# A change to a kernel

A Trainium2 kernel in raw Bass. Each change is traced through the code before it is run; then its result is given, and at the end why.

## The inputs

From the reference program:

~~~python
D_MODEL = 1024
BATCH = 1
SEQ = 1024
DEPTH = 1
CHUNK = 64
HEAD_DIM = 64
SB_HEADS = D_MODEL // 4 // HEAD_DIM
SB_WIDTH = SB_HEADS * HEAD_DIM
SB_BLOCK = 128
LRU_WIDTH = D_MODEL // 2
LRU_BLOCKS = 8
LRU_BLOCK_DIM = LRU_WIDTH // LRU_BLOCKS
LRU_C = 8.0
CONV_WIDTH = 4
SWA_HEADS = D_MODEL // 4 // HEAD_DIM
SWA_KV_HEADS = 2
SWA_GROUP = SWA_HEADS // SWA_KV_HEADS
SWA_WIDTH = SWA_HEADS * HEAD_DIM
SWA_KV_WIDTH = SWA_KV_HEADS * HEAD_DIM
WINDOW = 128
WINDOW_CHUNKS = WINDOW // CHUNK
REL_BUCKETS = 32
REL_MAX_DIST = 128
D_MIX = SB_WIDTH + LRU_WIDTH + SWA_WIDTH
D_IN = 3 * SB_WIDTH + 2 * LRU_WIDTH + SWA_WIDTH + 2 * SWA_KV_WIDTH
D_FF = 4 * D_MODEL
EPS = 1e-6
NEG_INF = -1e30
kernel_name = "hymba_style_sb_rglru_swa_encoder"
_drawn_inputs = setup_inputs
def setup_inputs(seed: int = 0) -> dict:
    key = jax.random.key(seed)
    ks = jax.random.split(key, 20)
    f32 = jnp.float32
    L = DEPTH
    def nrm(k, shape, scale):
        return jax.random.normal(k, shape, f32) * scale
    def gain(k, shape):
        return 1.0 + 0.05 * jax.random.normal(k, shape, f32)
    a0 = jax.random.uniform(ks[10], (L, LRU_WIDTH), f32, 0.9, 0.999)
    return {
        "x": jax.random.normal(ks[0], (BATCH, SEQ, D_MODEL), f32),
        "g_pre_mix": gain(ks[1], (L, D_MODEL)),
        "w_in": nrm(ks[2], (L, D_MODEL, D_IN), D_MODEL ** -0.5),
        "conv_w": nrm(ks[3], (L, CONV_WIDTH, LRU_WIDTH), CONV_WIDTH ** -0.5),
        "conv_b": nrm(ks[4], (L, LRU_WIDTH), 0.01),
        "lru_wa": nrm(ks[5], (L, LRU_BLOCKS, LRU_BLOCK_DIM, LRU_BLOCK_DIM), LRU_BLOCK_DIM ** -0.5),
        "lru_ba": nrm(ks[6], (L, LRU_WIDTH), 0.01),
        "lru_wx": nrm(ks[7], (L, LRU_BLOCKS, LRU_BLOCK_DIM, LRU_BLOCK_DIM), LRU_BLOCK_DIM ** -0.5),
        "lru_bx": nrm(ks[8], (L, LRU_WIDTH), 0.01),
        "lru_lambda": jnp.log(a0) - jnp.log1p(-a0),
        "swa_sinks": nrm(ks[9], (L, SWA_HEADS), 0.5),
        "rel_bias": nrm(ks[11], (REL_BUCKETS, SWA_HEADS), 0.5),
        "g_group": gain(ks[12], (L, D_MIX)),
        "w_out": nrm(ks[13], (L, D_MIX, D_MODEL), D_MIX ** -0.5),
        "g_post_mix": gain(ks[14], (L, D_MODEL)),
        "g_pre_mlp": gain(ks[15], (L, D_MODEL)),
        "w_ff_in": nrm(ks[16], (L, D_MODEL, D_FF), D_MODEL ** -0.5),
        "w_ff_out": nrm(ks[17], (L, D_FF, D_MODEL), D_FF ** -0.5),
        "g_post_mlp": gain(ks[18], (L, D_MODEL)),
    }
def setup_inputs(seed=0):
    import zlib
    import numpy as np
    out = dict(_drawn_inputs(seed))
    spreads = {}
    factors = {'lru_ba': 41.591, 'lru_bx': 29.392, 'swa_sinks': 200.0}
    for name, (base, spread) in spreads.items():
        noise = np.random.default_rng([zlib.crc32(name.encode()), seed]).standard_normal(out[name].shape)
        drawn = base * np.exp(spread * noise) if base else spread * noise
        out[name] = __import__('jax').numpy.asarray(drawn.astype(out[name].dtype))
    for name, factor in factors.items():
        out[name] = (out[name] * factor).astype(out[name].dtype)
    return out
~~~

## The kernel

This version passes the check below. Parts that the changes do not touch are left out, as marked.

~~~python
import math
from contextlib import ExitStack
import numpy as np
import concourse.bass as bass
from concourse import mybir
F32 = mybir.dt.float32
F32R = mybir.dt.float32r
U32 = mybir.dt.uint32
ALU = mybir.AluOpType
ACT = mybir.ActivationFunctionType
AX_X = mybir.AxisListType.X
P = 128
BANK = 512
S = 1024
D = 1024
HEAD = 64
CHUNK = 64
DFF = 4 * D
LRU_TILES = 4
# ... lines 20 to 23 left out
CONV_WIDTH = 4
SCALE = 1.0 / math.sqrt(HEAD)
GELU_C = 2.0 * math.sqrt(2.0 / math.pi)
TOK = S // P
KD = D // P
HALVES = S // BANK
GRANULE = 256
IN_COLS = [768, 1024, 1280, 1536, 0, 256, 512, 1792, 2048]
N_IN = len(IN_COLS)
OUT_K = 4
N_OUT = 4
# ... lines 35 to 37 left out
G0 = N_IN + N_OUT
REL_BUCKETS = 32
REL_SPAN = 3 * CHUNK - 1
def bucket_onehot():
    starts = [0, 1, 2, 3, 4, 5, 6, 7, 8, 12, 16, 23, 32, 46, 64, 91]
    table = np.zeros((REL_BUCKETS, REL_SPAN + 1), np.float32)
    for m in range(REL_SPAN):
        rel = m - (2 * CHUNK - 1)
        bucket = sum(abs(rel) >= s for s in starts) - 1
        table[bucket + (REL_BUCKETS // 2 if rel > 0 else 0), m] = 1.0
    return table
def encoder_layer(nc, x, g_pre_mix, w_in, conv_w, conv_b, lru_wa, lru_ba, lru_wx, lru_bx,
                  lru_lambda, swa_sinks, rel_bias, g_group, w_out, g_post_mix, g_pre_mlp,
                  w_ff_in, w_ff_out, g_post_mlp, onehot, out):
    h_dram = nc.dram_tensor("h_spill", [S, D], F32, kind="Internal").ap()
    rel_dram = nc.dram_tensor("rel_row", [4, REL_SPAN + 1], F32, kind="Internal").ap()
    with ExitStack() as ctx:
        K = 1024
        base = (nc.sbuf_base + 31) // 32 * 32
        ACT_AT, W_AT, STAGE_AT, Y_AT, X_AT, WORK_AT, CONST_AT = (
            base, base + 64 * K, base + 96 * K, base + 104 * K, base + 136 * K,
            base + 176 * K, base + 200 * K)
        cursor = [CONST_AT]
        def at(name, shape, offset, dt=F32):
            return nc.alloc_sbuf_tensor_at(name, shape, dt, offset=offset)
        def const(name, width):
            t = at(name, [P, width], cursor[0])
# ... lines 65 to 67 left out
            return ctx.enter_context(nc.semaphore(name))
        act_hi = at("act_hi", [P, KD, S], ACT_AT, F32R)
        act_lo = at("act_lo", [P, KD, S], ACT_AT + 32 * K, F32R)
        vtok = at("vtok", [P, TOK, 256], ACT_AT)
        cvtok = at("cvtok", [P, TOK, P], ACT_AT + 8 * K)
        cvshift = at("cvshift", [P, TOK, P], ACT_AT + 12 * K)
# ... lines 74 to 83 stand in the diff
        h_back = at("h_back", [P, TOK, D], ACT_AT)
        junk_tail = at("junk_tail", [P, D], ACT_AT + 32 * K)
        w_hi = at("w_hi", [P, 2, 2048], W_AT, F32R)
        w_lo = at("w_lo", [P, 2, 2048], W_AT + 16 * K, F32R)
        stage = at("stage", [P, 2, 1024], STAGE_AT)
        y = at("y", [P, TOK, D], Y_AT)
        xr = at("xr", [P, 10, S], X_AT)
        f_hi = at("f_hi", [P, OUT_K, S], X_AT, F32R)
        f_lo = at("f_lo", [P, OUT_K, S], X_AT + 16 * K, F32R)
        relu = at("relu", [P, 2, S], X_AT + 32 * K)
        work = at("work", [P, 6, S], WORK_AT)
        f_sq = at("f_sq", [P, 2, S], WORK_AT)
# ... lines 96 to 99 left out
        g_pre_mix_c = const("g_pre_mix_c", KD)
        g_pre_mlp_c = const("g_pre_mlp_c", KD)
        g_group_c = const("g_group_c", KD)
        conv_w_c = const("conv_w_c", CONV_WIDTH * LRU_TILES)
        conv_b_c = const("conv_b_c", LRU_TILES)
        ba_c = const("ba_c", LRU_TILES)
        bx_c = const("bx_c", LRU_TILES)
        lam_c = const("lam_c", LRU_TILES)
        lam_t = const("lam_t", LRU_TILES)
        decay_c = const("decay_c", LRU_TILES)
        neg_decay_c = const("neg_decay_c", LRU_TILES)
        sink_c = const("sink_c", 4)
        rel_c = const("rel_c", 4)
# ... lines 113 to 123 left out
        gate_w = work[:, 5, :].rearrange("p (m c f) -> p m c f", m=2, c=LRU_TILES)
        onehot_c = work[0:REL_BUCKETS, 0, 0:REL_SPAN + 1]
        rel_row = work[0:4, 1, 0:REL_SPAN + 1]
        flip = work[0:CHUNK, 3, 0:P]
        rel_slide = work[0:CHUNK, 2, 0:4 * P].rearrange("p (h k) -> p h k", h=4)
        ps = ctx.enter_context(nc.psum_tensor("ps", [P, 8, BANK], F32))
        x_loaded = [sem(f"x_loaded{i}") for i in range(2)]
        gain_loaded, consts_loaded = sem("gain_loaded"), sem("consts_loaded")
# ... lines 132 to 134 left out
        gate_w_zero, gate_w_loaded = sem("gate_w_zero"), sem("gate_w_loaded")
# ... lines 136 to 160 left out
        expo_ready, w_raw, w_masked, pv_done, o_copied = (
            sem("expo_ready"), sem("w_raw"), sem("w_masked"),
            sem("pv_done"), sem("o_copied"))
        sq_summed = sem("sq_summed")
        grp_sq, grp_sum, grp_var, grp_rs0, mix_hi, mix_lo = (
            sem("grp_sq"), sem("grp_sum"), sem("grp_var"), sem("grp_rs0"),
            sem("mix_hi"), sem("mix_lo"))
        y_ready, y_added = sem("y_ready"), sem("y_added")
        xb_loaded = [sem(f"xb_loaded{i}") for i in range(2)]
        rows_loaded, y_scaled, h_ready, h_stored = (
            sem("rows_loaded"), sem("y_scaled"), sem("h_ready"), sem("h_stored"))
# ... lines 172 to 189 left out
        o_t = [work[:, 0, :], work[:, 1, :], *[xr[:, 4 + c, :] for c in range(LRU_TILES)],
# ... lines 191 to 201 left out
        def slot_free(eng, g, q=None, m=None):
            if q is None:
                if 2 <= g < N_IN + 2:
                    eng.wait_ge(proj_ready, 4 * (g - 1))
                elif g >= N_IN + 2:
                    eng.wait_ge(y_ready, banks_out(g - 1 - N_IN))
            elif m == 1:
                eng.wait_ge(y_ready, Y0 + 16 * q)
            elif m < 4:
                eng.wait_ge(hid_ready, 8 * q + 4 * (m - 1))
            else:
                eng.wait_ge(y_ready, Y0 + 16 * q + 8)
        SB = [(p, half, j, max(0, P * j - BANK * half))
              for p in range(2) for half in range(HALVES)
              for j in reversed(range(4 * (half + 1)))]
# ... lines 217 to 222 left out
        def diagonal(s):
            return SB[s][2] * P >= SB[s][1] * BANK
# ... lines 225 to 237 left out
        for s in range(FILL_FROM, len(SB)):
            for slot in range(2):
                for _ in range(2 if slot == 0 or s % 3 else 1):
                    if slot and k == 0 or N_EARLY == FILL_BANKS:
                        break
                    FILL[s][slot].append((N_EARLY, k))
                    k = (k + 1) % OUT_K
                    if k == 0:
                        N_EARLY += 1
                        break
        assert k == 0
        def bank_out(n):
# ... lines 250 to 255 stand in the diff
            def half_granule(dst, src, piece, slot):
                if not (isinstance(piece, int) and piece < 2):
                    sp.wait_ge(w_lo_ready, piece - 1)
                sp.dma_start(dst, src).then_inc(stage_loaded[slot], 16)
            def load_in(g, w, col):
                for s in range(2):
                    half_granule(stage[:, s, :].rearrange("p (k n) -> p k n", k=4),
                                 w[BANK * s:BANK * (s + 1), bass.ds(col, GRANULE)]
                                 .rearrange("(k p) n -> p k n", p=P), 2 * g + s, s)
            def load_out(g, w, rows, col):
                for s in range(2):
                    half_granule(stage[:, s, :].rearrange("p (k n) -> p k n", k=2),
                                 w[bass.ds(rows[s], 2 * P), col:col + BANK]
                                 .rearrange("(k p) n -> p k n", p=P), 2 * g + s, s)
            for half in range(2):
                for i in range(4 * half, 4 * half + 4):
# ... lines 272 to 277 stand in the diff
                    sp.wait_ge(rel_copied, 1)
                    sp.dma_start(rel_dram, rel_row).then_inc(rel_stored, 16)
                    sp.wait_ge(rel_stored, 16)
                    sliding = bass.AP(rel_dram.tensor, 0, [[1, CHUNK], [REL_SPAN + 1, 4], [1, P]])
# ... lines 282 to 289 stand in the diff
                    .then_inc(xb_loaded[0], 16)
            sp.wait_ge(mix_lo, KD)
            sp.wait_ge(grp_sq, KD)
            for i in range(4):
                sp.dma_start(work[:, i, :], x[0, P * (i + 4):P * (i + 5), :])\
                    .then_inc(xb_loaded[1], 16)
            sp.wait_ge(grp_var, 3)
            sp.dma_start(work[:, 4, :], g_post_mix.partition_broadcast(P)).then_inc(rows_loaded, 16)
            load_in(G0, w_ff_in[0], 0)
            load_in(G0 + 1, w_ff_in[0], GRANULE)
            for i in range(TOK):
                sp.wait_ge(h_ready, i + 1)
                sp.dma_start(h_dram[P * i:P * (i + 1), :], y[:, i, :]).then_inc(h_stored, 16)
            sp.wait_ge(h_ready, TOK)
            sp.wait_ge(rows_loaded, 16)
            sp.dma_start(work[:, 4, :], g_post_mlp.partition_broadcast(P)).then_inc(rows_loaded, 16)
            load_out(G0 + 2, w_ff_out[0], (0, 2 * P), 0)
            load_out(G0 + 3, w_ff_out[0], (0, 2 * P), 512)
            with sp.Fori(1, N_STEPS) as q:
                g = G0 + 4 * q
# ... lines 310 to 312 left out
                load_out(g + 2, w_ff_out[0], rows, 0)
                load_out(g + 3, w_ff_out[0], rows, 512)
            sp.wait_ge(h_stored, 16 * TOK)
            sp.wait_ge(hid_ready, 8 * N_STEPS)
            sp.dma_start(h_back[:, :, :], h_dram.rearrange("(i p) d -> p i d", p=P))\
                .then_inc(h_loaded, 16)
            for i in range(TOK):
                sp.wait_ge(out_ready, i + 1)
                sp.dma_start(out[0, P * i:P * (i + 1), :], y[:, i, :]).then_inc(out_stored, 16)
            sp.wait_ge(out_stored, 16 * TOK)
        N_CONST_LOADS = 10
        @block.gpsimd
        def _(pool):
# ... lines 326 to 335 left out
            nc.gpsimd.memset(gate_w, 0.0).then_inc(gate_w_zero, 1)
# ... lines 337 to 343 left out
            for c in range(LRU_TILES):
                g = xr[:, 4 + c, :]
                poly = work[:, 4, :]
# ... lines 347 to 350 left out
                after(nc.gpsimd.tensor_scalar(poly, poly, 0.044715, 1.0, ALU.mult, ALU.add))
                nc.gpsimd.tensor_tensor(poly, poly, g, ALU.mult).then_inc(gelu_poly, 1)
            def sum_squares(grp, tiles):
                pool.wait_ge(grp_sq, sum(len(x) for x in GROUPS[:grp + 1]))
                while len(tiles) > 1:
                    for a, b in zip(tiles[0::2], tiles[1::2]):
                        ins = nc.gpsimd.tensor_tensor(a, a, b, ALU.add)
# ... lines 358 to 361 left out
            sum_squares(0, [xr[:, c, :] for c in range(LRU_TILES)])
            pool.wait_ge(win_out, 4)
            after(nc.gpsimd.memset(neg_ones[:, :], -1.0))
            nc.gpsimd.affine_select(out=neg_tri[:, :], in_=neg_ones[:, :], compare_op=ALU.is_ge,
# ... lines 366 to 376 left out
            for s, (p, half, j, c0) in enumerate(SB):
                if diagonal(s):
                    pool.wait_ge(log_raw, s + 1)
                    keep_before(sb_l[:, s % 2, :, c0:c0 + P]).then_inc(log_masked, 1)
                if s:
                    weights_mask(s - 1)
                if s == 1:
# ... lines 384 to 390 stand in the diff
                                        x_again[:, i, :] if i < 4 else work[:, i - 4, :],
                                        ALU.add).then_inc(h_ready, 1)
            pool.wait_ge(h_loaded, 16)
            for i in range(TOK):
                pool.wait_ge(out_scaled, i + 1)
                nc.gpsimd.tensor_tensor(y[:, i, :], y[:, i, :], h_back[:, i, :], ALU.add)\
                    .then_inc(out_ready, 1)
        @block.tensor
        def _(pe):
            def three_passes(dst, stat, mov, first, last):
# ... lines 401 to 408 stand in the diff
                    elif k == 0:
                        pe.wait_ge(h_ready, 4 * (half + 1))
                    if t >= 4:
                        pe.wait_ge(u_lo_ready, first + t - 3)
                    elif first:
                        pe.wait_ge(y_added, Y0 - 3 + t)
                    for i in range(4):
                        mm = nc.tensor.transpose(ps[:, 4 + t % 4, P * i:P * (i + 1)],
                                                 y[:, 4 * half + i, P * k:P * (k + 1)], ident[:, :])
                    mm.then_inc(xt_ready, 1)
            def feature_major(slot, n, half, last_inc, first=None, g=None):
                whi, wlo = w_slot(w_hi, slot, "in"), w_slot(w_lo, slot, "in")
                for k in range(KD):
                    if first is not None:
                        pe.wait_ge(u_lo_ready, first + KD * half + k + 1)
# ... lines 424 to 426 left out
                    toks = slice(BANK * half, BANK * (half + 1))
                    mm = three_passes(ps[:, 2 * n + half, :],
                                      (whi[:, k, cols], wlo[:, k, cols]),
                                      (act_hi[:, k, toks], act_lo[:, k, toks]),
                                      k == 0, k == KD - 1)
                mm.then_inc(last_inc, 1)
# ... lines 433 to 440 stand in the diff
                    pe.wait_ge(tables_ready, 1)
                for i in range(TOK):
                    mm = nc.tensor.matmul(ps[:, 6 + i // 4, P * (i % 4):P * (i % 4 + 1)],
                                          rstd[:, i:i + 1].to_broadcast([P, P]), ident[:, :],
                                          start=True, stop=True)
                mm.then_inc(rs_spread, 1)
                feature_major(g % 2, 1, 1, inc)
            def token_major(slot, a_hi, a_lo, s, ks, bank, first=0, last=OUT_K - 1):
                whi, wlo = w_slot(w_hi, slot, "out"), w_slot(w_lo, slot, "out")
                for k in ks:
                    toks = slice(P * s, P * (s + 1))
                    mm = three_passes(ps[:, bank, :],
                                      (a_hi[:, k, toks], a_lo[:, k, toks]),
                                      (whi[:, k, :], wlo[:, k, :]), k == first, k == last)
                return mm
            pe.wait_ge(flip_ready, 1)
            def gates(c):
                pe.wait_ge(conv_ready, c + 1)
                if c == 0:
                    pe.wait_ge(gate_w_loaded, 16 * 16)
# ... lines 461 to 463 left out
                for m in range(2):
                    for half in range(HALVES):
                        mm = nc.tensor.matmul(ps[:, 4 + 2 * m + half, :], gate_w[:, m, c, :],
                                              work[:, 0, BANK * half:BANK * (half + 1)],
# ... lines 468 to 470 left out
            pe.wait_ge(consts_loaded, 16 * N_CONST_LOADS)
            nc.tensor.matmul(ps[0:4, 4, 0:REL_SPAN + 1], rel_c[0:REL_BUCKETS, :], onehot_c,
                             start=True, stop=True).then_inc(rel_summed, 1)
            for g in range(1, N_IN):
                pe.wait_ge(w_lo_ready, 2 * (g + 1))
                for half in range(HALVES):
                    for n in range(2):
                        pe.wait_ge(proj_copied, 4 * g + 2 * half + n - 3)
                        feature_major(g % 2, n, half, proj_ready)
                if g == 1:
                    pe.wait_ge(rel_back, 16)
                    pe.wait_ge(rel_copied, 1)
                    nc.tensor.matmul(ps[:, 5, :], flip, work[0:CHUNK, 2, 0:4 * P], start=True,
                                     stop=True).then_inc(band_ready, 1)
                if 2 <= g < 2 + LRU_TILES:
                    gates(g - 2)
            def group_sums(grp, bank, squares):
                pe.wait_ge(sq_summed, grp + 1)
                for i in range(TOK):
                    mm = nc.tensor.matmul(ps[:, bank, i:i + 1], squares[:, P * i:P * (i + 1)],
                                          ones[:, :], start=i == 0, stop=True,
                                          skip_group_check=True)
                mm.then_inc(grp_sum, 1)
# ... lines 494 to 504 left out
            def window_scores(h):
# ... lines 506 to 508 left out
                if h == 0:
                    pe.wait_ge(proj_copied, 4 * N_IN)
# ... lines 511 to 560 left out
            def scores(s):
                p, half, j, c0 = SB[s]
# ... lines 563 to 594 left out
            def weighted(s):
                p, half, j, c0 = SB[s]
                masked(pe, s, w_raw, w_masked)
                if first_of_chain(s):
                    if chain_of(s):
                        pe.wait_ge(o_copied, chain_of(s))
                    else:
                        pe.wait_ge(win_pt, 4)
                for a in range(2):
                    mm = nc.tensor.matmul(
                        ps[HEAD * a:HEAD * (a + 1), 4, c0:],
                        vtok[:, j, P * p + HEAD * a:P * p + HEAD * (a + 1)],
# ... lines 607 to 609 left out
            def recurrent_out(n, ks=range(OUT_K)):
                g, s = divmod(n, TOK)
                if s == 0 and ks[0] == 0:
                    pe.wait_ge(w_lo_ready, 2 * (N_IN + g + 1))
                if ks[0]:
                    pass
                elif n == 0:
                    pe.wait_ge(mix_lo, 4)
                    pe.wait_ge(grp_var, 2)
                elif n < N_EARLY:
                    pe.wait_ge(y_added, n)
                elif n < N_EARLY + 4:
                    if n == N_EARLY:
                        pe.wait_ge(y_added, N_EARLY)
                        pe.wait_ge(carry_copied, adds(len(SB) - 1))
                    if bank_out(n) == 4:
                        pe.wait_ge(o_copied, 4)
                else:
                    pe.wait_ge(y_added, n - 3)
                mm = token_major((N_IN + g) % 2, f_hi, f_lo, s, ks, bank_out(n))
                if ks[-1] == OUT_K - 1:
                    mm.then_inc(y_ready, 1)
            scores(0)
            pe.wait_ge(tables_ready, 2)
            for s in range(len(SB)):
# ... lines 635 to 641 left out
                if s:
                    weighted(s - 1)
                if s == 2:
                    group_sums(1, 5, work[:, 4, :])
                for n, k in FILL[s][1]:
                    recurrent_out(n, [k])
# ... lines 648 to 665 stand in the diff
                    if first and a == 0:
                        first_granule(2 * KD, G0, hid_ready)
                        continue
                    pe.wait_ge(w_lo_ready, 2 * (g + 1))
                    for half in range(HALVES):
                        for n in range(2):
                            pe.wait_ge(hid_relu, 4 * q + 2 * a + n - 1)
                            feature_major((G0 + a) % 2, n, half, hid_ready)
                for c in range(2):
                    slot = (G0 + c) % 2
                    g = G0 + 4 * q + 2 + c
                    pe.wait_ge(w_lo_ready, 2 * (g + 1))
                    def bank_free(s):
                        pe.wait_ge(y_added, Y0 + 16 * q + 8 * c + s - 3)
                    if c == 0:
                        for s in range(2):
# ... lines 682 to 684 left out
                            token_major(slot, f_hi, f_lo, s, range(OUT_K - 1), 4 + s % 4)
                        pe.wait_ge(hid_lo, 4 * q + 4)
                        for s in range(2):
                            token_major(slot, f_hi, f_lo, s, [OUT_K - 1], 4 + s % 4)\
                                .then_inc(y_ready, 1)
                    for s in range(2 if c == 0 else 0, TOK):
                        bank_free(s)
                        token_major(slot, f_hi, f_lo, s, range(OUT_K), 4 + s % 4)\
                            .then_inc(y_ready, 1)
# ... lines 694 to 697 left out
        def _(act):
# ... lines 699 to 703 left out
            def split_hi(g, slot, q=None, m=None):
                slot_free(act, g, q, m)
                for s in range(2):
                    act.wait_ge(stage_loaded[s], 16 * (g + 1))
                    nc.scalar.copy(w_hi[:, slot, 1024 * s:1024 * (s + 1)], stage[:, s, :])\
                        .then_inc(w_hi_ready, 1)
            n_squares = [0]
            def squares(i, junk):
                if n_squares[0]:
                    act.wait_ge(sumsq_ready, n_squares[0])
                n_squares[0] += 1
                nc.scalar.activation(junk, y[:, i, :], ACT.Square,
                                     accum_out=sumsq[:, i:i + 1]).then_inc(sumsq_ready, 1)
            def first_rsqrt(cols, ready):
# ... lines 718 to 721 left out
                after(nc.scalar.activation(ln_var[:, cols], sumsq[:, cols], ACT.Ln,
                                           scale=1.0 / D, bias=eps_c[:, :]))
                nc.scalar.activation(rs0[:, cols], ln_var[:, cols], ACT.Exp, scale=-0.5)\
# ... lines 725 to 731 left out
            def group_rsqrt(grp):
                cols = slice(TOK * grp, TOK * (grp + 1))
                act.wait_ge(grp_var, grp + 1)
                after(nc.scalar.activation(ln_var[:, cols], var[:, cols], ACT.Ln))
                nc.scalar.activation(rs0[:, cols], ln_var[:, cols], ACT.Exp, scale=-0.5)\
                    .then_inc(grp_rs0, 1)
            def round_inputs(first, half, gain):
                for k in range(KD):
                    t = first + KD * half + k
                    act.wait_ge(xt_ready, t + 1)
                    nc.scalar.activation(act_hi[:, k, BANK * half:BANK * (half + 1)],
                                         ps[:, 4 + t % 4, :], ACT.Copy, scale=gain[:, k:k + 1])\
                        .then_inc(u_hi_ready, 1)
# ... lines 745 to 771 stand in the diff
            split_hi(0, 0)
            act.wait_ge(eps_ready, 1)
            for i in range(4):
                squares(i, work[:, 4, :])
            act.wait_ge(x_loaded[1], 64)
            for i in range(4, TOK):
                squares(i, work[:, 4, :])
# ... lines 779 to 785 left out
            def recurrent(c):
                a, b, cc, dd, poly = (work[:, 0, :], xr[:, c, :], work[:, 1, :], work[:, 2, :],
                                      work[:, 4, :])
                act.wait_ge(gates_ready, c + 1)
                nc.scalar.activation(b, ps[:, 4:6, :], ACT.Sigmoid,
                                     bias=ba_c[:, c:c + 1]).then_inc(gate_sig, 1)
# ... lines 792 to 796 left out
                nc.scalar.activation(cc, ps[:, 6:8, :], ACT.Sigmoid,
                                     bias=bx_c[:, c:c + 1]).then_inc(gate_sig, 1)
                act.wait_ge(gelu_poly, c + 1)
                nc.scalar.activation(poly, poly, ACT.Sigmoid, scale=GELU_C).then_inc(gelu_sig, 1)
                act.wait_ge(gate_sig, 2 * c + 2)
                nc.scalar.activation(dd, b, ACT.Tanh, scale=decay_c[:, c:c + 1])\
                    .then_inc(decay_ready, 1)
                act.wait_ge(decay_ready, 2 * c + 1)
                nc.scalar.activation(b, b, ACT.Exp, scale=neg_decay_c[:, c:c + 1])\
# ... lines 806 to 808 left out
            for g in range(N_IN):
# ... lines 810 to 815 left out
                if 3 <= g < 3 + LRU_TILES:
                    recurrent(g - 3)
                if g == 3 + LRU_TILES:
                    act.wait_ge(lru_done, LRU_TILES)
                    for c in range(LRU_TILES):
                        nc.scalar.activation(xr[:, c, :], o_t[2 + c], ACT.Square)\
# ... lines 822 to 830 left out
            def window_exp(h):
# ... lines 832 to 834 left out
                nc.scalar.activation(sink_e[:, TOK * b:TOK * (b + 1)],
                                     m_row[:, TOK * b:TOK * (b + 1)], ACT.Exp, scale=-1.0,
                                     bias=sink_c[:, h:h + 1]).then_inc(win_exp, 1)
            window_exp(0)
            window_exp(1)
            group_rsqrt(0)
            for h in range(4):
# ... lines 842 to 846 left out
                if h % 2:
                    act.wait_ge(win_out, h + 1)
                    nc.scalar.copy(o_t[6 + h // 2], ps[:, 6:8, :].rearrange("p b n -> p (b n)"))\
# ... lines 850 to 852 left out
                nc.scalar.activation(f_hi[:, h, :], o_t[2 + h], ACT.Copy,
                                     scale=g_group_c[:, 2 + h:3 + h]).then_inc(mix_hi, 1)
            act.wait_ge(win_copied, 2)
            for n in range(2):
                nc.scalar.activation(work[:, 4 + n, :], o_t[6 + n], ACT.Square)\
                    .then_inc(grp_sq, 1)
            def weights_exp(s):
                c0 = SB[s][3]
                act.wait_ge(expo_ready, s + 1)
                if s >= 2:
                    act.wait_ge(pv_done, s - 1)
# ... lines 864 to 869 stand in the diff
                nc.scalar.copy(o_t[p][:, BANK * half:BANK * (half + 1)], ps[:, 4, :])\
                    .then_inc(o_copied, 1)
            for s in range(len(SB)):
                c0 = SB[s][3]
                e = sb_e[:, s % 2, :, c0:]
                act.wait_ge(z_abs, s + 1)
# ... lines 876 to 879 left out
                if not first_of_chain(s):
                    c1 = SB[s - 1][3]
                    act.wait_ge(carry_ready, carries(s - 1))
                    if adds(s) > 1:
                        act.wait_ge(carry_added, adds(s) - 1)
                    nc.scalar.copy(sb_carry[:, :, c1:], ps[:, 6:8, c1:]).then_inc(carry_copied, 1)
                if s >= 2 and last_of_chain(s - 2):
                    output_copy(s - 2)
                if s == 4:
# ... lines 889 to 900 stand in the diff
                split_hi(N_IN + 2, N_IN % 2)
            group_rsqrt(2)
            split_hi(N_IN + 3, (N_IN + 1) % 2)
            split_hi(G0, G0 % 2)
            for j in range(4):
                act.wait_ge(y_added, banks_out(3) + 4 * (j + 1))
# ... lines 907 to 915 stand in the diff
            round_inputs(2 * KD, 1, g_pre_mlp_c)
            spread_copy()
            def hidden(q, n):
                act.wait_ge(hid_relu, 4 * q + n + 1)
                act.wait_ge(y_ready, Y0 + 16 * q)
                nc.scalar.activation(f_hi[:, n, :], relu[:, n % 2, :], ACT.Square)\
                    .then_inc(hid_hi, 1)
            def mlp_step(q, last):
                g = G0 + 4 * q
                split_hi(g + 1, (G0 + 1) % 2, q, 1)
                hidden(q, 0)
                hidden(q, 1)
                split_hi(g + 2, G0 % 2, q, 2)
                hidden(q, 2)
                hidden(q, 3)
                split_hi(g + 3, (G0 + 1) % 2, q, 3)
                if not last:
                    split_hi(g + 4, G0 % 2, q, 4)
# ... lines 934 to 938 left out
            for j in range(4):
                act.wait_ge(y_added, Y0 + 16 * (N_STEPS - 1) + 8 + 2 * (j + 1))
                for i in (2 * j, 2 * j + 1):
                    squares(i, junk_tail[:, :])
                first_rsqrt(slice(2 * j, 2 * j + 2), 7 + j)
        @block.vector
        def _(dve):
# ... lines 946 to 950 left out
            def split_lo(g, slot):
                for s in range(2):
                    dve.wait_ge(w_hi_ready, 2 * g + s + 1)
                    cols = slice(1024 * s, 1024 * (s + 1))
                    nc.vector.tensor_tensor(w_lo[:, slot, cols], stage[:, s, :],
                                            w_hi[:, slot, cols].bitcast(F32), ALU.subtract)\
                        .then_inc(w_lo_ready, 1)
            def newton(cols):
# ... lines 959 to 961 left out
                after(nc.vector.tensor_scalar(t, t, -0.5, 1.5, ALU.mult, ALU.add))
# ... lines 963 to 969 left out
            def group_variance(grp, bank):
                cols = slice(TOK * grp, TOK * (grp + 1))
                dve.wait_ge(grp_sum, grp + 1)
                nc.vector.tensor_scalar(var[:, cols], ps[:, bank, 0:TOK],
                                        1.0 / (P * len(GROUPS[grp])), EPS, ALU.mult, ALU.add)\
                    .then_inc(grp_var, 1)
            def group_rsqrt(grp):
                dve.wait_ge(grp_rs0, grp + 1)
                after(newton(slice(TOK * grp, TOK * (grp + 1))))
# ... lines 979 to 990 left out
            dve.wait_ge(consts_loaded, 16 * N_CONST_LOADS)
# ... lines 992 to 1040 left out
            def copy_scaled(g, half, n):
                dve.wait_ge(proj_ready, 4 * g + 2 * half + n + 1)
                toks = slice(BANK * half, BANK * (half + 1))
                src = ps[:, 2 * n + half, :]
                scale = SCALE if g in (4, 7) else 1.0
# ... lines 1046 to 1109 left out
            def rest_group(n, k, hi, lo, at_k):
                dve.wait_ge(mix_hi, n + 1)
                nc.vector.scalar_tensor_tensor(
                    out=lo[:, at_k, :], in0=o_t[k], scalar=g_group_c[:, k:k + 1],
                    in1=hi[:, at_k, :].bitcast(F32), op0=ALU.mult, op1=ALU.subtract)\
                    .then_inc(mix_lo, 1)
# ... lines 1116 to 1120 left out
            group_rsqrt(0)
            window_norm(1)
            for h in range(2, 4):
                window_max(h)
                rest_group(h - 2, h, f_hi, f_lo, h - 2)
            for h in range(2, 4):
                window_norm(h)
                rest_group(h, h + 2, f_hi, f_lo, h)
# ... lines 1129 to 1134 left out
            def recurrent_row(n):
                g, s = divmod(n, TOK)
                dve.wait_ge(y_ready, n + 1)
                dst = (y_early if s < 4 else y)[:, s, BANK * g:BANK * (g + 1)]
                nc.vector.tensor_scalar(dst, ps[:, bank_out(n), :], rstd[:, s:s + 1], None,
                                        ALU.mult).then_inc(y_added, 1)
            minus_abs(0)
            for s in range(len(SB)):
# ... lines 1143 to 1147 left out
                nc.vector.scalar_tensor_tensor(
                    out=sb_l[:, s % 2, :, c0:], in0=ps[:, 2 * (s % 2):2 * (s % 2) + 2, c0:],
                    scalar=0.0, in1=sb_e[:, s % 2, :, c0:], op0=ALU.max, op1=ALU.add)\
                    .then_inc(log_raw, 1)
                if not first_of_chain(s):
# ... lines 1153 to 1156 left out
                    nc.vector.tensor_tensor(z, z, sb_carry[:, :, c1:], ALU.add)\
                        .then_inc(carry_added, 1)
                for n in range(early(s - 1) if s else 0, early(s)):
                    recurrent_row(n)
                if s + 1 < len(SB):
                    minus_abs(s + 1)
                if s == 3:
                    group_variance(1, 5)
                if s == 5:
# ... lines 1166 to 1182 stand in the diff
                                               in1=row_g, op0=ALU.mult, op1=ALU.mult)\
                    .then_inc(inc, 1)
            def norm_pair(j, ready, inc):
                rsqrt(slice(2 * j, 2 * j + 2), ready)
                for i in (2 * j, 2 * j + 1):
                    scaled_row(i, work[:, 4, :], inc)
            for g in range(2, N_OUT):
                cols = slice(BANK * (g % 2), BANK * (g % 2 + 1))
                for s in range(TOK):
                    for grp in (1, 2):
                        n = banks_out(g) + 2 * s + grp - 1
# ... lines 1194 to 1199 stand in the diff
                            in1=(y_early if grp == 1 and s < 4 else y)[:, s, cols],
                            op0=ALU.mult, op1=ALU.add).then_inc(y_added, 1)
                    if g == 3 and s % 2 and s > 1:
# ... lines 1203 to 1213 stand in the diff
            dve.wait_ge(rs_row_ready, 2)
            dve.wait_ge(h_stored, 16 * TOK)
            def hidden(q, n, start):
                b = n % 2
                dve.wait_ge(hid_ready, 8 * q + 4 * (n // 2) + 3 + n % 2)
                if not (start and n < 2):
# ... lines 1220 to 1232 left out
            def add_y(q, c, s, start):
                cols = slice(BANK * c, BANK * (c + 1))
                dve.wait_ge(y_ready, Y0 + 16 * q + 8 * c + s + 1)
                if start:
                    nc.vector.tensor_copy(y[:, s, cols], ps[:, 4 + s % 4, :])\
                        .then_inc(y_added, 1)
                else:
                    nc.vector.tensor_tensor(y[:, s, cols], ps[:, 4 + s % 4, :], y[:, s, cols],
                                            ALU.add).then_inc(y_added, 1)
            def mlp_step(q, start=False, last=False):
                g = G0 + 4 * q
                split_lo(g + 1, (G0 + 1) % 2)
                hidden(q, 0, start)
                hidden(q, 1, start)
                split_lo(g + 2, G0 % 2)
                hidden(q, 2, start)
                hidden(q, 3, start)
                split_lo(g + 3, (G0 + 1) % 2)
                for s in range(TOK):
                    add_y(q, 0, s, start)
                if not last:
                    split_lo(g + 4, G0 % 2)
                for s in range(TOK):
                    add_y(q, 1, s, start)
                    if last and s % 2 and s > 1:
# ... lines 1258 to 1281 left out
~~~

## The check

Each version is built for the chip and then run in the instruction-level simulator with its race detector on. The run must end, and the outputs must be finite and agree with the reference within bounds. A version can fail by a data race, a semaphore race, a deadlock, NaN or inf, wrong values, a read of memory that it has not written, or a refusal by the build. The simulator fills memory that was never written with NaN and refuses most reads of bytes that still belong to an earlier tile.

## Change 1, to the kernel above

~~~diff
--- before.py
+++ after.py
@@ -74,10 +74,10 @@
         sb_e = at("sb_e", [P, 2, 2, BANK], ACT_AT + 16 * K)
         sb_l = at("sb_l", [P, 2, 2, BANK], ACT_AT + 24 * K)
         sb_w = at("sb_w", [P, 2, 2, BANK], ACT_AT + 32 * K)
-        neg_tri = at("neg_tri", [P, P], ACT_AT + 8 * K)
-        neg_ones = at("neg_ones", [P, P], ACT_AT + 8 * K + 512)
+        sb_carry = at("sb_carry", [P, 2, BANK], X_AT + 32 * K)
+        neg_tri = at("neg_tri", [P, P], X_AT + 36 * K)
+        neg_ones = at("neg_ones", [P, P], X_AT + 36 * K + 512)
         x_again = at("x_again", [P, 4, D], ACT_AT + 16 * K)
-        sb_carry = at("sb_carry", [P, 2, BANK], ACT_AT + 12 * K)
         y_early = at("y_early", [P, 4, D], ACT_AT + 48 * K)
         swa_p = at("swa_p", [P, 2, TOK, P], ACT_AT + 44 * K)
         swa_pt = at("swa_pt", [P, 2, TOK, P], ACT_AT + 52 * K)
@@ -250,6 +250,7 @@
             return 5 if n < N_EARLY else 4 + n % 4
         def early(s):
             return sum(k == OUT_K - 1 for slots in FILL[:s] for slot in slots for _, k in slot)
+        MIX_STEPS = (8, 10)
         SPLIT_STEP = next((s for s in range(len(SB)) if early(s) >= TOK), len(SB))
         @block.sync
         def _(sp):
@@ -272,6 +273,27 @@
                     sp.dma_start(y[:, i, :], x[0, P * i:P * (i + 1), :])\
                         .then_inc(x_loaded[half], 16)
                 load_in(half, w_in[0], IN_COLS[half])
+            sp.dma_start(onehot_c, onehot).then_inc(consts_loaded, 16)
+            sp.dma_start(rel_c[0:REL_BUCKETS, :], rel_bias).then_inc(consts_loaded, 16)
+            with nc.allow_non_contiguous_dma(reason="small vectors of one element a partition"):
+                for dst, src in ((g_pre_mlp_c, g_pre_mlp), (g_group_c, g_group)):
+                    sp.dma_start(dst[:, :], src[0].rearrange("(k p) -> p k", p=P))\
+                        .then_inc(consts_loaded, 16)
+                for dst, src in ((conv_b_c, conv_b), (ba_c, lru_ba), (bx_c, lru_bx),
+                                 (lam_c, lru_lambda)):
+                    sp.dma_start(dst[:, :], src[0].rearrange("(c p) -> p c", p=P))\
+                        .then_inc(consts_loaded, 16)
+                sp.dma_start(conv_w_c[:, :].rearrange("p (w c) -> p w c", w=CONV_WIDTH),
+                              conv_w[0].rearrange("w (c p) -> p w c", p=P))\
+                    .then_inc(consts_loaded, 16)
+            sp.dma_start(sink_c[:, :], swa_sinks.partition_broadcast(P))\
+                .then_inc(consts_loaded, 16)
+            sp.wait_ge(gate_w_zero, 1)
+            for m, w in enumerate((lru_wa, lru_wx)):
+                for blk in range(2 * LRU_TILES):
+                    r = HEAD * (blk % 2)
+                    sp.dma_start(gate_w[r:r + HEAD, m, blk // 2, r:r + HEAD], w[0, blk])\
+                        .then_inc(gate_w_loaded, 16)
             for g in range(2, N_IN):
                 load_in(g, w_in[0], IN_COLS[g])
                 if g == 2:
@@ -282,8 +304,8 @@
                     sp.dma_start(rel_slide, sliding).then_inc(rel_back, 16)
             for n in range(2):
                 load_out(N_IN + n, w_out[0], (2 * P, 4 * P), 512 * n)
-            load_out(N_IN + 2, w_out[0], (6 * P, 0), 0)
-            load_out(N_IN + 3, w_out[0], (6 * P, 0), 512)
+            load_out(N_IN + 2, w_out[0], (0, 6 * P), 0)
+            load_out(N_IN + 3, w_out[0], (0, 6 * P), 512)
             sp.wait_ge(expo_ready, len(SB))
             for i in range(4):
                 sp.dma_start(x_again[:, i, :], x[0, P * i:P * (i + 1), :])\
@@ -384,7 +406,7 @@
                     sum_squares(1, [work[:, 4, :], work[:, 5, :]])
             weights_mask(len(SB) - 1)
             sum_squares(2, [work[:, 4, :], work[:, 5, :]])
-            for i in range(TOK):
+            for i in range(TOK - 2):
                 pool.wait_ge(xb_loaded[i // 4], 64)
                 pool.wait_ge(y_scaled, i + 1)
                 nc.gpsimd.tensor_tensor(y[:, i, :], y[:, i, :],
@@ -401,8 +423,8 @@
                 nc.tensor.matmul(dst, stat[0], mov[0], start=first, stop=False)
                 nc.tensor.matmul(dst, stat[0], mov[1], start=False, stop=False)
                 return nc.tensor.matmul(dst, stat[1], mov[0], start=False, stop=last)
-            def turn_inputs(first, half):
-                for k in range(KD):
+            def turn_inputs(first, half, ks=range(KD)):
+                for k in ks:
                     t = KD * half + k
                     if k == 0 and first == 0:
                         pe.wait_ge(x_loaded[half], 64)
@@ -433,8 +455,9 @@
             def first_granule(first, g, inc):
                 turn_inputs(first, 0)
                 feature_major(g % 2, 0, 0, inc, first, g)
+                turn_inputs(first, 1, range(4))
                 feature_major(g % 2, 1, 0, inc)
-                turn_inputs(first, 1)
+                turn_inputs(first, 1, range(4, KD))
                 feature_major(g % 2, 0, 1, inc, first, g)
                 pe.wait_ge(rstd_ready, 1 if first == 0 else 6)
                 if first == 0:
@@ -648,18 +671,20 @@
             weighted(len(SB) - 1)
             for n in range(N_EARLY, 2 * TOK):
                 recurrent_out(n)
-            group_sums(2, 0, work[:, 4, :])
             for g in range(2, N_OUT):
                 slot = (N_IN + g) % 2
                 pe.wait_ge(w_lo_ready, 2 * (N_IN + g + 1))
-                pe.wait_ge(mix_lo, KD)
                 for s in range(TOK):
                     n = banks_out(g) + 2 * s
-                    for part in range(2):
-                        pe.wait_ge(y_added, n + part - 3)
-                        token_major(slot, act_hi, act_lo, s, (2 * part, 2 * part + 1),
-                                    bank_out(n + part), first=2 * part, last=2 * part + 1)\
-                            .then_inc(y_ready, 1)
+                    if n == 2 * TOK:
+                        pe.wait_ge(o_copied, 4)
+                    for i, k in enumerate((2, 0)):
+                        pe.wait_ge(mix_lo, 6 + 2 * i)
+                        pe.wait_ge(y_added, n + i - 3)
+                        token_major(slot, act_hi, act_lo, s, (k, k + 1), bank_out(n + i),
+                                    first=k, last=k + 1).then_inc(y_ready, 1)
+                    if g == 2 and s == 0:
+                        group_sums(2, 0, work[:, 4, :])
             def mlp_step(q, first):
                 for a in range(2):
                     g = G0 + 4 * q + a
@@ -745,27 +770,6 @@
             with nc.allow_non_contiguous_dma(reason="one element a partition"):
                 act.dma_start(g_pre_mix_c[:, :], g_pre_mix[0].rearrange("(k p) -> p k", p=P))\
                     .then_inc(gain_loaded, 16)
-            act.dma_start(onehot_c, onehot).then_inc(consts_loaded, 16)
-            act.dma_start(rel_c[0:REL_BUCKETS, :], rel_bias).then_inc(consts_loaded, 16)
-            with nc.allow_non_contiguous_dma(reason="small vectors of one element a partition"):
-                for dst, src in ((g_pre_mlp_c, g_pre_mlp), (g_group_c, g_group)):
-                    act.dma_start(dst[:, :], src[0].rearrange("(k p) -> p k", p=P))\
-                        .then_inc(consts_loaded, 16)
-                for dst, src in ((conv_b_c, conv_b), (ba_c, lru_ba), (bx_c, lru_bx),
-                                 (lam_c, lru_lambda)):
-                    act.dma_start(dst[:, :], src[0].rearrange("(c p) -> p c", p=P))\
-                        .then_inc(consts_loaded, 16)
-                act.dma_start(conv_w_c[:, :].rearrange("p (w c) -> p w c", w=CONV_WIDTH),
-                              conv_w[0].rearrange("w (c p) -> p w c", p=P))\
-                    .then_inc(consts_loaded, 16)
-            act.dma_start(sink_c[:, :], swa_sinks.partition_broadcast(P))\
-                .then_inc(consts_loaded, 16)
-            act.wait_ge(gate_w_zero, 1)
-            for m, w in enumerate((lru_wa, lru_wx)):
-                for blk in range(2 * LRU_TILES):
-                    r = HEAD * (blk % 2)
-                    act.dma_start(gate_w[r:r + HEAD, m, blk // 2, r:r + HEAD], w[0, blk])\
-                        .then_inc(gate_w_loaded, 16)
             nc.scalar.preload_act_table_set("natural_log_exp_and_others")
             act.wait_ge(gain_loaded, 16)
             round_inputs(0, 0, g_pre_mix_c)
@@ -864,6 +868,9 @@
                 nc.scalar.activation(sb_w[:, s % 2, :, c0:],
                                      ps[:, 2 * (s % 2):2 * (s % 2) + 2, c0:], ACT.Exp)\
                     .then_inc(w_raw, 1)
+            def round_group(k, at_k):
+                nc.scalar.activation(act_hi[:, at_k, :], o_t[k], ACT.Copy,
+                                     scale=g_group_c[:, k:k + 1]).then_inc(mix_hi, 1)
             def output_copy(s):
                 p, half = SB[s][:2]
                 act.wait_ge(pv_done, s + 1)
@@ -889,12 +896,13 @@
                     group_rsqrt(1)
                 if s == SPLIT_STEP:
                     split_hi(N_IN + 2, N_IN % 2)
+                if s in MIX_STEPS:
+                    round_group(MIX_STEPS.index(s) + 6, MIX_STEPS.index(s) + 2)
             weights_exp(len(SB) - 1)
             output_copy(len(SB) - 1)
             act.wait_ge(o_copied, 4)
-            for n, k in enumerate((6, 7, 0, 1)):
-                nc.scalar.activation(act_hi[:, n, :], o_t[k], ACT.Copy,
-                                     scale=g_group_c[:, k:k + 1]).then_inc(mix_hi, 1)
+            for k in range(2):
+                round_group(k, k)
             for n in range(2):
                 nc.scalar.activation(work[:, 4 + n, :], o_t[n], ACT.Square).then_inc(grp_sq, 1)
             if SPLIT_STEP == len(SB):
@@ -907,9 +915,13 @@
                 for i in (2 * j, 2 * j + 1):
                     squares(i, work[:, 5, :])
                 first_rsqrt(slice(2 * j, 2 * j + 2), 2 + j)
+                if j >= 2:
+                    for i in (2 * j - 4, 2 * j - 3):
+                        act.wait_ge(h_ready, i + 1)
+                        squares(i, work[:, 5, :])
             act.wait_ge(y_ready, Y0)
             round_inputs(2 * KD, 0, g_pre_mlp_c)
-            for i in range(TOK):
+            for i in range(4, TOK):
                 act.wait_ge(h_ready, i + 1)
                 squares(i, work[:, 5, :])
             first_rsqrt(slice(0, TOK), 6)
@@ -1166,17 +1178,17 @@
                     group_rsqrt(1)
                 if s == SPLIT_STEP:
                     split_lo(N_IN + 2, N_IN % 2)
+                if s in MIX_STEPS:
+                    n = MIX_STEPS.index(s)
+                    rest_group(4 + n, 6 + n, act_hi, act_lo, 2 + n)
             left = list(range(early(len(SB) - 1), 2 * TOK))
-            for i, k in enumerate((6, 7, 0, 1)):
-                if left:
-                    recurrent_row(left.pop(0))
-                rest_group(4 + i, k, act_hi, act_lo, i)
+            for k in range(2):
+                recurrent_row(left.pop(0))
+                rest_group(6 + k, k, act_hi, act_lo, k)
             for n in left:
                 recurrent_row(n)
             if SPLIT_STEP == len(SB):
                 split_lo(N_IN + 2, N_IN % 2)
-            group_variance(2, 0)
-            group_rsqrt(2)
             def scaled_row(i, row_g, inc):
                 row = y[:, i, :]
                 nc.vector.scalar_tensor_tensor(out=row, in0=row, scalar=rstd[:, i:i + 1],
@@ -1194,6 +1206,9 @@
                         dve.wait_ge(y_ready, n + 1)
                         if grp == 2 or s >= 4:
                             dve.wait_ge(y_added, n)
+                        if g == 2 and s == 0 and grp == 2:
+                            group_variance(2, 0)
+                            group_rsqrt(2)
                         nc.vector.scalar_tensor_tensor(
                             out=y[:, s, cols], in0=ps[:, bank_out(n), :],
                             scalar=rstd[:, TOK * grp + s:TOK * grp + s + 1],
@@ -1203,11 +1218,16 @@
                         if s == 3:
                             dve.wait_ge(rows_loaded, 16)
                         norm_pair(s // 2 - 1, s // 2 + 1, y_scaled)
-                if g < N_OUT - 1:
-                    split_lo(N_IN + g + 1, (N_IN + g + 1) % 2)
-                else:
-                    split_lo(G0, G0 % 2)
+                    if g == 3 and s == 0:
+                        split_lo(G0, G0 % 2)
+                if g == 2:
+                    split_lo(N_IN + 3, (N_IN + 3) % 2)
             norm_pair(3, 5, y_scaled)
+            dve.wait_ge(y_scaled, TOK)
+            dve.wait_ge(h_ready, TOK - 2)
+            for i in range(TOK - 2, TOK):
+                nc.vector.tensor_tensor(y[:, i, :], y[:, i, :], work[:, i - 4, :], ALU.add)\
+                    .then_inc(h_ready, 1)
             rest_inputs(2 * KD, 0, g_pre_mlp_c)
             rsqrt(slice(0, TOK), 6)
             rest_inputs(2 * KD, 1, g_pre_mlp_c)
~~~

### Trace

1. Hunks in order.
 - Layout: `sb_carry` (4 KiB) goes to X_AT+32K; `neg_tri`, `neg_ones` go to X_AT+36K, the bytes of `xr[:, 8]`, `xr[:, 9]` and `relu`.
 - `MIX_STEPS = (8, 10)` is new.
 - SP: ten constant loads and sixteen `gate_w` loads move from ACT to SP, after the first two granules. `load_out` of 11 and 12 takes rows (0, 6P).
 - Pool: residual add runs for six rows.
 - PE: `turn_inputs` takes `ks`; half 1 is turned in two parts; the output loop takes k=2 then k=0; `group_sums(2, 0)` moves after the first pair.
 - ACT: `round_group` at steps 8 and 10; early `squares` of rows 0 to 3.
 - DVE: `rest_group` at 8 and 10; group 2 variance inside g=2, s=0; `split_lo(G0)` at g=3, s=0; rows 6 and 7 added on DVE.

2. New addresses. `xr` is 10 tiles of 4 KiB from X_AT, so tile 8 is 32K to 36K and tile 9 is 36K to 40K. `sb_carry` fills tile 8 exactly; the two tables take 1 KiB of tile 9. Does a projection still live there? Pool writes the tables after `pool.wait_ge(win_out, 4)`, and PE reads them after `tables_ready` 2. The copy into tiles 8 and 9 is left out. `recurrent_row` sends s<4 to `y_early`, which suggests that y[0..3] hold the live SB operands, while y[4..7] are overwritten early; tiles 8 and 9 are then window data, dead after `win_out` 4. Later `relu` writes wait on `hid_ready`, after every PE read, since matmuls complete in program order.

3. Are `o_t[6]`, `o_t[7]` in those tiles? Their line is cut. SP loads x into `work` 0 to 3 only after `mix_lo` KD, which fits `o_t[0], o_t[1], o_t[6], o_t[7]` being those four. No printed line puts them in xr 8 or 9.

4. Early rounding. `act_hi[2]`, `act_hi[3]` are ACT_AT+8K to 16K: formerly `cvtok`, `cvshift`, then the tables and carry, now moved away. ACT waited `win_out` 4 at h=3, so the window reads are over. `act_lo[2]`, `[3]` are 40K to 48K; `sb_w` ends at 40K and `y_early` begins at 48K. `swa_p` (44K to 52K) is already dead by the same window wait. DVE writes after `mix_hi` 5 and 6, which follow ACT's window wait.

5. Numbers of `mix_hi`: four for the recurrent tiles, 5 at step 8, 6 at step 10, then 7 and 8. DVE waits n+1 = 5, 6, 7, 8. Does DVE block ACT at step 8? DVE has by then issued `log_raw` 9 and `minus_abs(9)`; ACT's step 8 needs `z_abs` 9 and work of earlier steps. Nothing there waits on `mix_lo` 5, so no cycle.

6. Final rows. `left.pop(0)` twice without a guard needs two entries. The fill loop completes at most two banks per three steps. Bank 5 serves group 1 until step 3, so a start near 4 gives `early(23)` at most 13, leaving 3. FILL_FROM itself is left out.

7. Matching weights. Slot rows 0,1 are now w_out rows 0 to 255 and rows 2,3 are 768 to 1023. `act_hi[0,1]` are `o_t[0,1]`, `act_hi[2,3]` are `o_t[6,7]`. The first bank of each pair uses k=2,3 and DVE scales it by group 1, the window group. Right.

8. PSUM. n=16 is bank 4, the SB output; `pe.wait_ge(o_copied, 4)` replaces what `mix_lo` KD gave. It also waits `y_added` 13 and `mix_lo` 6. n=17, bank 5, waits `y_added` 14 and `mix_lo` 8; with N_EARLY at most 14 that covers the bank's last user. `group_sums(2, 0)` uses bank 0, whose last exponentials precede `o_copied` 4 on ACT.

9. Group 2 cycle? PE issues n=16, n=17, then sums after `sq_summed` 3. DVE at grp 2 waits `y_ready` 18, then `grp_sum` 3, then `grp_rs0` 3. ACT's `group_rsqrt(2)` waits `grp_var` 3 only. DVE's `after` orders the new `rstd` before its scalar read. No cycle.

10. Granules. `split_lo(13)` at g=3, s=0 needs `w_hi_ready` 28. ACT's `split_hi(13)` waits `y_ready` 32, all of g=2, and the load. SP's pieces 26 and 27 wait `w_lo_ready` 25 and 26, given by `split_lo(12)` at the end of g=2. Slot 1 is free while g=3 reads slot 0.

11. Residual. Pool makes `h_ready` 1 to 6; DVE waits `y_scaled` 8 and `h_ready` 6 before incrementing to 7 and 8, so no wait has two possible producers. `work[:, 2]`, `[:, 3]` are the loads for rows 6 and 7. Is their DMA seen? Pool waited all 64 of `xb_loaded[1]` at i=4 before `h_ready` 5, so DVE inherits it. Operands are SBUF from partition 0.

12. Early squares. At j=2 ACT waits `h_ready` 1 and 2. `norm_pair(0)` ran at s=3, before the `y_added` that j=2 needs. At j=3, `norm_pair(1)` at s=5 gives rows 2 and 3. Overwriting `sumsq[:, 0:4]` follows `y_scaled`, hence DVE's use of the old sums. Later, ACT waits `h_ready` 7 and 8 after `round_inputs` half 0; DVE's adds stand before `rest_inputs` and need nothing from ACT then.

13. Turning half 1. t=8 to 11 use banks 4 to 7 and wait `u_lo_ready` first+5 to first+8. The interleaved `feature_major(1, half 0)` uses bank 2 and columns 0 to 511; ACT writes columns 512 upward. For first=16 the `h_ready` 8 wait comes earlier, but DVE supplies it without PE. For first=0 `x_loaded[1]` is SP's alone.

14. Moved constants. Ten loads match `N_CONST_LOADS`. SP now reaches them after pieces 2 and 3 wait `w_lo_ready` 1 and 2. Could DVE wait `consts_loaded` before `split_lo(0)`? That would close a cycle. ACT's `split_hi(0, 0)` is before any printed constant wait, and PE waits for constants only after `first_granule`. On DVE the constant wait comes after lines 979 to 990, which are left out; whether `split_lo(0, 0)` stands there is undecided. `gate_w_zero` previously blocked ACT ahead of all its compute, so Pool gives it without ACT.

15. Weighing. No printed line fails. The riskiest new accesses are the tables and carry in xr tiles 8 and 9, closed by `pool.wait_ge(win_out, 4)` and the window order. The remaining open risk is a start-up deadlock from step 14, resting on unseen lines. The forecast is a pass.

Verdict before the run: it passes the check (chance of passing: 75 in 100).

### Result

The version passed the check.

## Why change 1 passed

A near version failed with a data race:

~~~text
PsumBankConflict: PSUM bank conflict (core 0): PE WRITE(ps) and the earlier Activation READ(ps) both use PSUM bank 4, partitions 0-31, and nothing orders them: the earlier instruction is Activation instruction #212 and engine PE is only synchronized with Activation instructions through #211.
Prior Instruction I-4013 : ACT TensorCopy wait:S[pv_done]>=24 out=[dt.float32@work_74_set+1536:[[6144, 128], [1, 512]]] in=[dt.float32@ps_set+2048:[[4096, 128], [1, 512]]]  update:S[o_copied]++1
[cut]
~~~

From that version to this one:

~~~diff
--- before.py
+++ after.py
@@ -677,4 +677,6 @@
                 for s in range(TOK):
                     n = banks_out(g) + 2 * s
+                    if n == 2 * TOK:
+                        pe.wait_ge(o_copied, 4)
                     for i, k in enumerate((2, 0)):
                         pe.wait_ge(mix_lo, 6 + 2 * i)
~~~

The easiest place to break is PSUM bank 4 at n = 16. `SB` has 24 entries, and the last `output_copy` waits for `pv_done` 24, then reads `ps[:, 4, :]` on ACT and increments `o_copied` to 4. At `n == 2 * TOK`, `bank_out(16)` is 4 + 16 % 4 = 4, so PE's next token-major product overwrites the bank.

In the kernel before the change `pe.wait_ge(mix_lo, KD)` ordered the two: ACT made the last roundings only after `act.wait_ge(o_copied, 4)`, and DVE's `mix_lo` 8 followed them. The loop now waits only for `mix_lo` 6 before its first product, a count that no longer implies the last copy. The `y_added` 13 wait does not name that copy either.

The added `pe.wait_ge(o_copied, 4)` orders it directly. Without it the near run names the pair: ACT instruction #212, a copy waiting `pv_done` 24 and updating `o_copied`, against a PE write to bank 4, with PE synchronised only through #211.

The message states the deciding rule. The Trainium skill's PSUM page agrees: two engines on one bank and quadrant collide, and the hardware does not arbitrate. A chip was not run.

The trace in hindsight. The forecast was right. Step 8 decided it: it put n = 16 in bank 4 and named `pe.wait_ge(o_copied, 4)` as the replacement for `mix_lo` KD, which the near run confirms. The closing step ranked the moved tables and carry as riskier. Steps 2 and 3 inferred the contents of left-out lines, and step 6 assumed a fill start near 4. The pass settles, in the simulator, the start-up deadlock left open in step 14 and the address doubts of steps 2 and 3.

To carry over. When a wait is lowered to a smaller semaphore count so that work starts earlier, list every access the larger count ordered, here the last ACT read of a PSUM bank, and check that each still has a wait before the bank is rewritten.
